# A change to a kernel

A Trainium2 kernel in raw Bass. Each change is traced through the code before it is run; then its result is given, and at the end why.

## The inputs

From the reference program:

~~~python
D_MODEL = 1024
BATCH = 1
SEQ = 1024
DEPTH = 1
DEC_BATCH = 8
DEC_SEQ = 4
PAST_LEN = 1024
PAGE_SIZE = 128
HEAD_DIM = 128
HEADS_PER_GROUP = 4
GROUP_WINDOWS = (128, 512, 2048)
GROUP_DILATIONS = (1, 4, 16)
N_GROUPS = 3
N_HEADS_A = N_GROUPS * HEADS_PER_GROUP
ATT_WIDTH = N_HEADS_A * HEAD_DIM
MERGE_WIDTH = HEADS_PER_GROUP * HEAD_DIM
ATT_SCALE = HEAD_DIM ** -0.5
LRU_WIDTH = D_MODEL
LRU_BLOCKS = 16
LRU_BLOCK = LRU_WIDTH // LRU_BLOCKS
CONV_WIDTH = 4
RG_C = 8.0
D_FF = 4 * D_MODEL
PLE_DIM = 256
REL_BUCKETS = 32
REL_MAX_DIST = 2048
NORM_EPS = 1e-6
NEG_INF = -1e30
SPLITS = (ATT_WIDTH, 2 * ATT_WIDTH, 3 * ATT_WIDTH, 3 * ATT_WIDTH + LRU_WIDTH,
          3 * ATT_WIDTH + 2 * LRU_WIDTH, 3 * ATT_WIDTH + 2 * LRU_WIDTH + D_MODEL)
IN_WIDTH = 3 * ATT_WIDTH + 2 * LRU_WIDTH + 2 * D_MODEL
kernel_name = 'dilated_swa_rglru_hybrid_step'
~~~

The reference program's inputs, by name, type and shape:

~~~text
x_prompt: float32 [1, 1024, 1024]
x_sample: float32 [8, 4, 1024]
p_prompt: float32 [1, 1, 1024, 256]
p_sample: float32 [1, 8, 4, 256]
cache_kv1: float32 [1, 8, 128, 2, 4, 128]
cache_kv2: float32 [1, 8, 512, 2, 4, 128]
cache_kv3: float32 [1, 8, 1024, 2, 4, 128]
state_conv: float32 [1, 8, 3, 1024]
state_lru: float32 [1, 8, 1024]
rel_bias: float32 [32, 12]
g_mix: float32 [1, 1024]
w_in: float32 [1, 1024, 8704]
g_q: float32 [1, 128]
g_k: float32 [1, 128]
w_oa: float32 [1, 512, 1024]
w_conv: float32 [1, 4, 1024]
b_conv: float32 [1, 1024]
w_rg_a: float32 [1, 16, 64, 64]
b_rg_a: float32 [1, 1024]
w_rg_i: float32 [1, 16, 64, 64]
b_rg_i: float32 [1, 1024]
lam: float32 [1, 1024]
w_ob: float32 [1, 1024, 1024]
w_o: float32 [1, 1024, 1024]
g_mlp: float32 [1, 1024]
w_up: float32 [1, 1024, 4096]
w_down: float32 [1, 4096, 1024]
g_ple: float32 [1, 1024]
w_ple_gate: float32 [1, 1024, 1024]
w_ple_in: float32 [1, 256, 1024]
~~~

## The kernel

This version passes the check below. Parts that the changes do not touch are left out, as marked.

~~~python
import math
from contextlib import ExitStack
import numpy as np
import concourse.bass as bass
from concourse import mybir
ALU = mybir.AluOpType
ACT = mybir.ActivationFunctionType
F32 = mybir.dt.float32
F32R = mybir.dt.float32r
AX_X = mybir.AxisListType.X
P = 128
D = 1024
KD = D // P
NP_ = 1024
DB, DS = 8, 4
NS = DB * DS
T = NP_ + NS
NCH = 3
CH = T // NCH
HD = 128
HG = 4
NG = 3
DIL = (1, 4, 16)
STRIDE = (1, 4, 8)
CK = (128, 128, 128)
CSLOT = (DB, NS, NS // 2)
NT = NP_ // P
TL = NT
# ... lines 29 to 49 left out
PKD = 2
PAIRS = 5
SLOTS = 9
# ... lines 53 to 84 left out
def build(nc, a):
    with ExitStack() as ctx:
        cursor = [16512]
        def alloc(name, shape, dt=F32):
            size = 4 * int(np.prod(shape[1:]))
            t = nc.alloc_sbuf_tensor_at(name, list(shape), dt, offset=cursor[0])
            cursor[0] += (size + 31) // 32 * 32
            return t
        ident_at = cursor[0]
        ident = alloc("ident", [P, P])
# ... lines 95 to 97 left out
        shared = dict(lam_tmp=alloc("lam_tmp", [P, 6, KD]), relb=alloc("relb", [BUCKETS + 1, NG * HG]))
        c_eps = alloc("c_eps", [P, 1])
        act_at = cursor[0]
        act_hi = alloc("act_hi", [P, KD, T], F32R)
        act_lo = alloc("act_lo", [P, KD, T], F32R)
        x_at = cursor[0]
        X = alloc("x_res", [P, KD, T])
        ring = (alloc("w_raw", [P, 2, KD, P]), alloc("w_hi", [P, 2, KD, P], F32R), alloc("w_lo", [P, 2, KD, P], F32R))
        phase_base = cursor[0]
        def sem(name):
            return ctx.enter_context(nc.semaphore(name))
        def vcol(name, k):
# ... lines 110 to 115 stand in the diff
        hid_dram = nc.dram_tensor("hid_dram", (NBLK, P, 7, 2, TH), F32, kind="Internal").ap()
        att_dram = nc.dram_tensor("att_dram", (HG + 1, P, T), F32, kind="Internal").ap()
# ... lines 118 to 124 stand in the diff
        for n in ("sel_loaded p_loaded wp_loaded vec_loaded const ident_done relb_done bias_psum bias_copied bias_stored table_stored "
                  "p_hi p_lo wp_hi wp_lo pin pev pe0_stored pe1_stored lam_a lam_v sq_x sum_x tot_x ln_x rs_x h h_hi h_lo").split():
            shared["S"][n] = sem("p_" + n)
        cursor[0] = phase_base
        attend = attention(nc, ctx, a, shared)
        cursor[0] = phase_base
# ... lines 131 to 158 left out
def prologue(nc, ctx, a, shared):
    sem, ident, ones, vec, clam, c_eps = \
        shared["sem"], shared["ident"], shared["ones"], shared["vec"], shared["clam"], shared["c_eps"]
    act_hi, act_lo, X, vcol, lt = shared["act_hi"], shared["act_lo"], shared["X"], shared["vcol"], shared["lam_tmp"]
    bias_dram, table_dram, pe_dram = shared["bias_dram"], shared["table_dram"], shared["pe_dram"]
# ... lines 164 to 166 left out
    S = shared["S"]
    x_loaded = [S[f"tile{k}_loaded"] for k in range(KD)]
    def placed(name, at, shape, dt=F32):
        return nc.alloc_sbuf_tensor_at(name, shape, dt, offset=at)
# ... lines 171 to 175 left out
    p_hi = placed("p_hi", shared["o_at"], [P, PKD, T], F32R)
    p_lo = placed("p_lo", shared["o_at"] + 2 * tile, [P, PKD, T], F32R)
    wp_hi = placed("wp_hi", shared["e_at"], [P, PKD, D], F32R)
    wp_lo = placed("wp_lo", shared["e_at"] + 4 * PKD * D, [P, PKD, D], F32R)
# ... lines 180 to 191 left out
    def sync(sp):
        def load_w(b):
            sp.dma_start(w_raw[:, b], a["w_qkv"][b]).then_inc(S[f"w{b}_loaded"], 16)
        def store_pe(m):
            sp.wait_ge(S["pev"], m + 1)
            sp.dma_start(pe_dram[m], stage[:, m % 2]).then_inc(S[f"pe{m % 2}_stored"], 16)
        def expand(g):
            for h in range(HG):
                row = bias_dram[g, h]
                src = bass.AP(row.tensor, row.offset, [[0, P], [1, TOEP]])
                sp.dma_start(table_dram[g, h], src).then_inc(S["table_stored"], 16)
# ... lines 203 to 213 left out
        sp.dma_start(shared["gqk"][:], a["g_qk"]).then_inc(S["once"], 16)
        sp.dma_start(shared["same_seq"][:], a["same_seq"]).then_inc(S["once"], 16)
        for g in range(NG):
            sp.wait_ge(S["bias_copied"], 2 * (g + 1))
            sp.dma_start(bias_dram[g], brow[:, g, :]).then_inc(S["bias_stored"], 16)
# ... lines 219 to 226 left out
    def gpsimd(pool):
# ... lines 228 to 231 left out
        pool.memset(ident[:], 0.0).then_inc(S["const"], 1)
# ... lines 233 to 235 left out
        for at, fill in ((shared["m_all"], 0.0), (shared["s_all"], 1.0), (shared["L"], 0.0)):
# ... lines 237 to 239 left out
    def scalar(act):
        def square(k):
# ... lines 242 to 244 left out
            act.activation(sq[:, k % 2], X[:, k], ACT.Square).then_inc(S["sq_x"], 1)
        def evict_pin(m):
# ... lines 247 to 249 left out
            act.activation(c3(stage[:, m % 2]), ps[m % 2][:, :, 0:CH], ACT.Copy).then_inc(S["pev"], 1)
# ... lines 251 to 256 left out
        def split_h(c, k):
            if (c, k) == (0, 0):
                act.wait_ge(S["bias_psum"], 2 * NG)
                act.wait_ge(S["p_lo"], PKD)
                act.wait_ge(S["wp_lo"], PKD)
            act.wait_ge(S["h"], KD * c + k + 1)
            act.activation(act_hi[:, k, part(c)], X[:, k, part(c)], ACT.Copy).then_inc(S["h_hi"], 1)
        act.preload_act_table_set("natural_log_exp_and_others")
        for k in range(PKD):
            act.wait_ge(S["p_loaded"], 16 * PKD)
            act.activation(p_hi[:, k], p_raw[:, k], ACT.Copy).then_inc(S["p_hi"], 1)
        for k in range(PKD):
            act.wait_ge(S["wp_loaded"], 16 * PKD)
            act.activation(wp_hi[:, k], wp_raw[:, k], ACT.Copy).then_inc(S["wp_hi"], 1)
# ... lines 271 to 277 left out
        act.activation(w_hi[:, 0], w_raw[:, 0], ACT.Copy).then_inc(S["whi"], 1)
# ... lines 279 to 301 left out
    def vector(dve):
        def add_square(k):
            dve.wait_ge(S["sq_x"], k + 1)
            if k == 1:
                dve.tensor_tensor(ssum[:], sq[:, 0], sq[:, 1], ALU.add).then_inc(S["sum_x"], 2)
            else:
                dve.wait_ge(S["sum_x"], k)
                dve.tensor_tensor(ssum[:], ssum[:], sq[:, k % 2], ALU.add).then_inc(S["sum_x"], 1)
        def scale_h(c, k):
            dve.wait_ge(S["rs_x"], c + 1)
            dve.scalar_tensor_tensor(out=X[:, k, part(c)], in0=X[:, k, part(c)], scalar=vcol("g_mix", k), in1=rstd[:, part(c)],
                                     op0=ALU.mult, op1=ALU.mult).then_inc(S["h"], 1)
# ... lines 314 to 342 left out
    def tensor(pe):
        def embed(m):
            s = m % 2
            if m == 0:
                pe.wait_ge(S["p_lo"], PKD)
                pe.wait_ge(S["wp_lo"], PKD)
# ... lines 349 to 381 left out
        pe.wait_ge(S["ln_x"], NCH)
    return dict(sync=sync, gpsimd=gpsimd, scalar=scalar, vector=vector, tensor=tensor)
def attention(nc, ctx, a, shared):
# ... lines 385 to 390 stand in the diff
    X, R = shared["X"], shared["R"]
    gqk = alloc("gqk", [P, 2])
    sq_at = shared["cursor"][0]
    sq = alloc("qk_sq", [P, 2, CH])
    sq_lo = nc.alloc_sbuf_tensor_at("qk_sq_lo", [P, 2, CH], F32R, offset=sq_at)
    rs_at = shared["cursor"][0]
    rs = alloc("qk_rs", [P, 2, CH])
    sq_hi = nc.alloc_sbuf_tensor_at("qk_sq_hi", [P, 2, CH], F32R, offset=rs_at)
    ones_r = alloc("ones_r", [P, P], F32R)
    lo_at = shared["cursor"][0]
    vT = alloc("v_t", [P, T])
    v = alloc("v_tok", [P, SLOTS, HD])
    kc_at = shared["cursor"][0]
    kc = alloc("kcache", [P, 2, 8, P])
    hi_at = shared["cursor"][0]
    qkt = [alloc(f"qkt{n}", [P, 2, T]) for n in range(2)]
    vc = [nc.alloc_sbuf_tensor_at(f"vcache{n}", [P, NS, HD], F32, offset=shared["x_at"] + n * (4 * KD * T - 4 * NS * HD)) for n in range(2)]
    bias = alloc("bias", [P, 2 * P])
    bias_s = alloc("bias_s", [NS, NS + P])
    bias_n = alloc("bias_n", [NS, DS])
    same_seq = alloc("same_seq", [NS, NS])
# ... lines 412 to 417 stand in the diff
    s_all = alloc("s_all", [P, NG * SLOTS])
    lse = alloc("lse", [P, NG * SLOTS])
    lse_row = alloc("lse_row", [NG * SLOTS, P])
    o_at = shared["cursor"][0]
    o0 = [alloc(f"o0_{n}", [P, T]) for n in range(2)]
    o1, o2 = alloc("o1", [P, T]), alloc("o2", [P, T])
# ... lines 424 to 429 stand in the diff
    att_lo = nc.alloc_sbuf_tensor_at("att_lo", [P, HG, T], F32R, offset=lo_at)
    shared.update(att_hi=att_hi, att_lo=att_lo, lo_at=lo_at, hi_at=hi_at, o_at=o_at, e_at=e_at, gqk=gqk, same_seq=same_seq,
                  m_all=m_all, s_all=s_all, L=L)
    assert hi_at - lo_at >= 4 * HG * T
    S = shared["S"]
    for n in ("w0_loaded w1_loaded whi wlo bias_loaded kc0_loaded kc1_loaded vc_loaded k_stored v_stored lse_stored e_loaded "
              "att_stored att_loaded att_hi att_lo once init2 initp proj sq_done ssum ln_done rs_done normed ones_done sq_hi_done sq_lo_done v_out vt_psum vt_done ga_out "
              "s_psum newb max_done nmax_done exp_done rcp_done p_norm pt_psum pt_ready o_psum o_ready new_used lt_ready "
# ... lines 438 to 446 stand in the diff
        return P if i < TL else NS
    def in_token_order(t, g):
        return t[:, 0:NP_] if g == 0 else t[:, 0:NP_].rearrange("p (r m) -> p m r", r=STRIDE[g])
# ... lines 450 to 460 left out
        at = c * CH // R
# ... lines 462 to 492 left out
    pN, pS, pPT = (shared["ps"][1][:, c] for c in range(NCH))
    pO, pX = (shared["pair"][:, c] for c in range(2))
    pLT, pSS, pLSE = pX[:, 0:NS], pX[0:NS, P:2 * P + NS], pX[0:NG * SLOTS, 384:512]
    def sync(sp):
# ... lines 497 to 502 left out
        def load_bias(s):
# ... lines 504 to 506 left out
            wait(sp, "max_done", PAIRS * s)
            hd = bias_dram[g, j]
            table = shared["table_dram"][g, j]
            table = bass.AP(table.tensor, table.offset + P - 1, [[TOEP - 1, P], [1, 2 * P]])
            sp.dma_start(bias[:], table).then_inc(S["bias_loaded"], 16)
            row = bass.AP(hd.tensor, hd.offset + TOEP, [[0, DB], [SB, DS], [1, DS]])
            sp.dma_start(bias_n[:], row).then_inc(S["bias_loaded"], 16)
            row = bass.AP(hd.tensor, hd.offset + TOEP + DS, [[0, DB], [SB, DS], [1, P]])
            sp.dma_start(bias_s[:, NS:NS + P], row).then_inc(S["bias_loaded"], 16)
        def load_cache(s, i):
            j, g = divmod(s, NG)
            if i < 4:
                n = CSLOT[g] // 4
                wait(sp, "kc_used", 4 * s + i - 1)
                sp.dma_start(kc[:, i % 2, 0:n, 0:CK[g]], a[f"kc{g}"][j, :, n * i:n * (i + 1)]).then_inc(S[f"kc{i % 2}_loaded"], 16)
            if i == 3:
                if s < 2:
# ... lines 524 to 529 stand in the diff
            t, done = (qkt[s % 2][:, 1], S["k_stored"]) if c == 0 else (vT, S["v_stored"])
            if c == 0:
                sp.wait_ge(S["normed"], 6 * (s + 1))
            else:
                sp.wait_ge(S["v_out"], 3 * (s + 1))
            if g == 0:
                sp.dma_start(a["kv0_t"][j, :, c], t[:, NP_ - P:T]).then_inc(done, 16)
            elif g == 1:
                sp.dma_start(a["kv1_t"][j, :, c], t[:, 0:NP_].rearrange("p (r n m) -> p r n m", r=4, n=2)[:, :, 1]).then_inc(done, 16)
                sp.dma_start(a["kv1_st"][j, :, c], t[:, NP_:T]).then_inc(done, 16)
            else:
# ... lines 541 to 555 stand in the diff
                    store_kv(cur, 1)
                    load_bias(cur)
                if i == 1 and g == 0 and j:
                    load_weights(j - 1)
                if i == 6 and g == 1 and 0 < j < HG:
                    wait(sp, "comb", j)
                    sp.dma_start(att_dram[j], o0[(j - 1) % 2][:]).then_inc(S["att_stored"], 16)
                if cur < NSTEP and i < 4:
# ... lines 564 to 566 left out
        def reload_heads():
            wait(sp, "o_psum", PAIRS * NSTEP)
            wait(sp, "v_stored", 16 * upto(A_K, NSTEP))
            wait(sp, "att_stored", 16 * (HG - 1))
            for j in range(HG - 1):
                sp.dma_start(att_raw[:, j], att_dram[j + 1]).then_inc(S["att_loaded"], 16)
        walk(body)
        wait(sp, "k_stored", 16 * upto(A_K, NSTEP))
        wait(sp, "v_stored", 16 * upto(A_K, NSTEP))
# ... lines 576 to 584 left out
    def scalar(act):
        def split_hi(b):
# ... lines 587 to 589 left out
            act.activation(w_hi[:, b % 2, 0:nk], w_raw[:, b % 2, 0:nk], ACT.Copy).then_inc(S["whi"], 1)
        def square(s, i):
            n = 6 * s + i
            act.wait_ge(S["proj"], SLOTS * s + i + 1)
# ... lines 594 to 597 left out
            act.activation(sq_hi[:, n % 2], sq[:, n % 2], ACT.Copy).then_inc(S["sq_hi_done"], 1)
        def inverse_rms(s, i):
# ... lines 600 to 602 left out
            act.activation(inv, pN[:, 0:CH], ACT.Ln, bias=c_eps[:], scale=1.0 / HD).then_inc(S["ln_done"], 1)
            act.wait_ge(S["ln_done"], n + 1)
            act.activation(inv, inv, ACT.Exp, scale=-0.5).then_inc(S["rs_done"], 1)
        def copy_v(s, i):
            c = i - 6
            act.wait_ge(S["proj"], SLOTS * s + i + 1)
# ... lines 609 to 614 left out
        def exps(s, p):
            g = s % NG
            act.wait_ge(S["nmax_done"], PAIRS * s + p + 1)
            for x, u in enumerate(pair_units(p)):
# ... lines 619 to 621 left out
                col = g * SLOTS + u
                ins = act.activation(l, l, ACT.Exp, bias=nmax[0:r, x:x + 1], accum_out=s_all[0:r, col:col + 1])
            ins.then_inc(S["exp_done"], 1)
        def copy_pt(s, p):
            g = s % NG
            n = PAIRS * s + p
            act.wait_ge(S["pt_psum"], n + 1)
            wait(act, "o_psum", n)
            if p < PAIRS - 1:
# ... lines 631 to 637 stand in the diff
            act.wait_ge(S["exp_done"], 15 * (jj + 1))
            wait(act, "lse_psum", jj)
            act.activation(lse[:], s_all[:], ACT.Ln).then_inc(S["lns"], 1)
        def weights(jj):
            act.wait_ge(S["sub"], 5 * (jj + 1))
            act.activation(e[:], e[:], ACT.Exp).then_inc(S["ex"], 1)
        def invert(jj):
            act.wait_ge(S["den"], jj + 1)
            act.activation(mx[:], mx[:], ACT.Ln).then_inc(S["den_ln"], 1)
            act.wait_ge(S["den_ln"], jj + 1)
            act.activation(mx[:], mx[:], ACT.Exp, scale=-1.0).then_inc(S["rec"], 1)
        def body(cur, nxt, i):
            core = cur is not None and cur < NSTEP
# ... lines 651 to 665 left out
            if cur is not None:
# ... lines 667 to 671 left out
                if core and i == 5:
                    act.wait_ge(S["kc_used"], 4 * (cur + 1))
                    wait(act, "s_psum", PAIRS * cur)
                    act.activation(lt_s[0:CK[g]], pLT[0:CK[g]], ACT.Copy).then_inc(S["lt_ready"], 1)
                if g == 0 and j and i == 0:
                    log_sums(j - 1)
                if g == 0 and j and i == 8:
                    weights(j - 1)
                if g == 1 and j and i == 2:
                    invert(j - 1)
        def copy_gate(s, i):
            m, c = divmod(SLOTS * (s - NSTEP) + i, NCH)
# ... lines 684 to 689 stand in the diff
                wait(act, "k_stored", 16 * upto(A_K, NSTEP))
                wait(act, "s_psum", PAIRS * NSTEP)
            if j < HG - 1:
                wait(act, "att_loaded", 16 * (HG - 1))
            else:
                wait(act, "comb", HG)
            src = att_raw[:, j] if j < HG - 1 else o0[j % 2][:]
            act.activation(att_hi[:, j], src, ACT.Copy).then_inc(S["att_hi"], 1)
# ... lines 698 to 701 left out
    def vector(dve):
# ... lines 703 to 730 left out
        def normalise(s, i):
            j, g = divmod(s, NG)
            kind, c = divmod(i, NCH)
# ... lines 734 to 738 left out
            if i == 0:
                wait(dve, "s_psum", PAIRS * (s - 1))
                wait(dve, "kc_used", 4 * (s - 1))
            if i == NCH:
                wait(dve, "k_stored", 16 * upto(A_K, max(s - 1, 0)))
            for dst, at in chunk_places(qkt[s % 2][:, kind], None, g, c):
                ins = dve.scalar_tensor_tensor(out=dst, in0=as_placed(pj[i % 3], at, g), scalar=gqk[:, kind:kind + 1],
                                               in1=as_placed(rs[:, n % 2], at, g), op0=ALU.mult, op1=ALU.mult)
# ... lines 747 to 754 stand in the diff
                ins = dve.tensor_copy(v[0:NS, TL], pPT[0:NS, 0:HD])
            ins.then_inc(S["vt_done"], 1)
        def scale_probs(s, p):
            g = s % NG
            n = PAIRS * s + p
            us = pair_units(p)
            r, col = rows(us[0]), g * SLOTS + us[0]
# ... lines 762 to 768 left out
            ins.then_inc(S["p_norm"], 1)
        def maxima(s, p):
            g = s % NG
            n = PAIRS * s + p
            us = pair_units(p)
            if p == 0:
                wait(dve, "bias_loaded", 16 * 3 * (s + 1))
                new = bias_s[:, 0:NS].rearrange("p (b t) -> p b t", t=DS)
                dve.tensor_tensor(new, bias_n[:].unsqueeze(1).to_broadcast([NS, DB, DS]),
                                  same_seq[:].rearrange("p (b t) -> p b t", t=DS), ALU.add).then_inc(S["newb"], 1)
# ... lines 779 to 784 stand in the diff
                r, nb = rows(u), keys(g, u)[1]
                if u == TL:
                    nk = NS + CK[g]
                    src, b = pSS[:, 0:nk], bias_s[:, 0:nk]
# ... lines 789 to 792 left out
                col = g * SLOTS + u
# ... lines 794 to 797 left out
            r, col = rows(us[0]), g * SLOTS + us[0]
            dve.tensor_scalar(nmax[0:r, 0:len(us)], m_all[0:r, col:col + len(us)], -1.0, None, ALU.mult).then_inc(S["nmax_done"], 1)
        def copy_out(s, p):
            j, g = divmod(s, NG)
            dve.wait_ge(S["o_psum"], PAIRS * s + p + 1)
            if p == 0 and g == 0:
# ... lines 804 to 809 stand in the diff
            dve.wait_ge(S["lse_psum"], jj + 1)
            wait(dve, "lse_stored", 16 * jj)
            dve.tensor_copy(lse_row[:], pLSE).then_inc(S["lse_copied"], 1)
        def over_groups(op, jj, g, done):
            src = e[:, 0] if g == 1 else mx
            if g == 2:
                dve.wait_ge(S["mx_a" if op == ALU.max else "den_a"], jj + 1)
            dve.tensor_tensor(shaped(mx, g, "token"), shaped(src, g, "token"), in_token_order(e[:, g], g), op)
            dve.tensor_tensor(mx[:, NP_:T], src[:, NP_:T], e[:, g, NP_:T], op).then_inc(S[done], 1)
        def max_lse(jj, g):
            dve.wait_ge(S["e_loaded"], 16 * (3 * (jj + 1)))
            over_groups(ALU.max, jj, g, ("mx_a", "mxd")[g - 1])
        def less_max(jj, g):
            dve.wait_ge(S["mxd"], jj + 1)
# ... lines 824 to 827 left out
                dve.tensor_tensor(eg, eg, in_group_order(mx, g), ALU.subtract).then_inc(S["sub"], 1)
                dve.tensor_tensor(e[:, g, NP_:T], e[:, g, NP_:T], mx[:, NP_:T], ALU.subtract).then_inc(S["sub"], 1)
        def denominators(jj, g):
            dve.wait_ge(S["ex"], jj + 1)
# ... lines 832 to 837 stand in the diff
            if part == 0:
                dve.wait_ge(S["prod"], 3 * (jj + 1))
                dve.wait_ge(S["rec"], jj + 1)
            g, done = ((1, "comb_a"), (2, "comb_b"))[part]
            dst, og = o0[jj % 2], o_of(jj, g)
            dve.tensor_tensor(shaped(dst, g, "token"), shaped(dst, g, "token"), in_token_order(og, g), ALU.add)
            dve.tensor_tensor(dst[:, NP_:T], dst[:, NP_:T], og[:, NP_:T], ALU.add).then_inc(S[done], 1)
            dve.wait_ge(S[done], jj + 1)
            if part == 1:
                dve.tensor_tensor(dst[:], dst[:], mx[:], ALU.mult).then_inc(S["comb"], 1)
        def split_head(j):
            dve.wait_ge(S["att_hi"], j + 1)
            if j == HG - 1:
                wait(dve, "o_psum", PAIRS * NSTEP)
            src = att_raw[:, j] if j < HG - 1 else o0[j % 2][:]
            dve.tensor_tensor(att_lo[:, j], src, att_hi[:, j].bitcast(F32), ALU.subtract).then_inc(S["att_lo"], 1)
        def body(cur, nxt, i):
            core = cur is not None and cur < NSTEP
# ... lines 856 to 865 left out
            if core and i < 3:
                copy_values(cur, i)
            if cur is not None:
                if core and 0 <= i - 2 < PAIRS:
                    maxima(cur, i - 2)
                if core and 0 <= i - 4 < PAIRS - 1:
# ... lines 872 to 877 stand in the diff
                if g == 0 and j and i == 1:
                    lse_rows(j - 1)
                if g == 0 and j:
# ... lines 881 to 896 left out
        wait(dve, "once", 16 * 2)
        dve.tensor_scalar(gqk[:, 0:1], gqk[:, 0:1], SCALE, None, ALU.mult).then_inc(S["init2"], 1)
# ... lines 899 to 902 left out
    def tensor(pe):
# ... lines 904 to 936 left out
        def transpose_values(s, t):
            pe.wait_ge(S["v_out"], 3 * (s + 1))
            wait(pe, "pt_ready", PAIRS * s)
# ... lines 940 to 962 left out
        def cached_logits(s, pc):
            j, g = divmod(s, NG)
            pe.wait_ge(S[f"kc{pc % 2}_loaded"], 16 * (2 * s + pc // 2 + 1))
            if pc == 0:
                pe.wait_ge(S["normed"], 6 * (s + 1))
                wait(pe, "max_done", PAIRS * s)
# ... lines 969 to 971 left out
            for c in range(n):
                at = 8 * pc + c * w
                ins = pe.matmul(pLT[0:CK[g], at:at + w], kc[:, pc % 2, c, 0:CK[g]], qkt[s % 2][:, 0, NP_ + at:NP_ + at + w],
                                start=True, stop=True)
            ins.then_inc(S["kc_used"], 1)
        def transpose_probs(s, p):
            g = s % NG
            n = PAIRS * s + p
            pe.wait_ge(S["p_norm"], n + 1)
# ... lines 981 to 988 stand in the diff
            ins.then_inc(S["pt_psum"], 1)
        def values(s, p):
            g = s % NG
            n = PAIRS * s + p
            pe.wait_ge(S["pt_ready"], n + 1)
            wait(pe, "o_ready", n)
            for at, (x, u, b, key, nb) in enumerate(blocks(g, p)):
                ins = pe.matmul(pO[:, x * P:(x + 1) * P], v[:, key], pt[:, at], start=b == 0, stop=b == nb - 1)
            ins.then_inc(S["o_psum"], 1)
        def sample_values(s, part):
            g = s % NG
            n = PAIRS * s + PAIRS - 1
# ... lines 1001 to 1009 stand in the diff
                ins = pe.matmul(pO[:, c * w:(c + 1) * w], vc[s % 2][0:CK[g], c], pt[0:CK[g], 0, c * w:(c + 1) * w],
                                start=False, stop=True, skip_group_check=True)
            if part == 3:
                ins.then_inc(S["o_psum"], 1)
        def lse_transpose(jj):
            pe.wait_ge(S["lse_done"], jj + 1)
            pe.wait_ge(S["max_done"], 15 * (jj + 1))
            pe.transpose(pLSE, lse[:], ident[:]).then_inc(S["lse_psum"], 1)
        def body(cur, nxt, i):
            core = cur is not None and cur < NSTEP
            project(nxt, i, lagged(cur, nxt, i, 2))
            if core and i < 3:
# ... lines 1022 to 1057 left out
        self.at = {p: n for n, p in enumerate(self.order)}
        assert len(self.order) == NPIECE
        self.slot, self.free, holder, count = [], [], [-1] * 8, [0, 0]
# ... lines 1061 to 1070 left out
        at = -1
# ... lines 1072 to 1092 left out
        self.at = {p: n for n, p in enumerate(self.order)}
        self.slot, self.before, count = {}, {}, [0, 0]
# ... lines 1095 to 1107 left out
def dense(nc, ctx, a, shared):
    cursor = shared["cursor"]
    alloc, sem, ones, vec, clam, c_eps, vcol = \
        shared["alloc"], shared["sem"], shared["ones"], shared["vec"], shared["clam"], shared["c_eps"], shared["vcol"]
    act_hi, act_lo, att_dram, act_at = shared["act_hi"], shared["act_lo"], shared["att_dram"], shared["act_at"]
# ... lines 1113 to 1149 left out
    def placed(name, at, shape, dt=F32):
        return nc.alloc_sbuf_tensor_at(name, shape, dt, offset=at)
# ... lines 1152 to 1160 left out
             enumerate((spare_at, shared["x_at"], shared["x_at"] + 4 * tile))]
    hraw = placed("hid_raw", spare_at, [P, 4, T])
    ring_at = shared["x_at"] + KD * tile
# ... lines 1164 to 1184 left out
    at, slot, before, block, done = R.at, R.slot, R.before, R.block, R.done
    S = shared["S"]
# ... lines 1187 to 1196 left out
        S[n] = sem("d_" + n)
# ... lines 1198 to 1208 left out
    def since(name, n):
        return S[name], again[name][1] + n if name in again else n
    def wait(eng, name, n):
        if n > 0:
            eng.wait_ge(S[name], n)
    def wait_evicted(eng, name, m):
        p = (name, m)
        eng.wait_ge(S[f"ev{slot[p]}"], before[p] + 1)
# ... lines 1217 to 1234 left out
        at = {2: 6, 7: 0, 4: 0}.get(m, 4 - 2 * (r % 2))
# ... lines 1236 to 1249 left out
    def wait_stored(eng, r, parts):
        name, before_it = stored(r)
        for part in parts:
            eng.wait_ge(*since(name + part, before_it + 16))
    def operand(n, j):
        o = HORDER[j][0]
        at = 2 * (n % 2)
# ... lines 1257 to 1266 left out
    def sync(sp):
# ... lines 1268 to 1332 left out
        def feed():
# ... lines 1334 to 1360 left out
            for k in range(KD):
                sp.dma_start(pe_out[k][:], shared["pe_dram"][k]).then_inc(S[f"tile{k}_loaded"], 16)
# ... lines 1363 to 1393 left out
    def tensor(pe):
        def product(name, m, hi, lo, ready=None, aside=False):
# ... lines 1396 to 1401 left out
            if (name, m) == ("ao", 0):
                pe.wait_ge(S["pt_ready"], PAIRS * HG * NG)
                pe.wait_ge(S["max_done"], PAIRS * HG * NG)
                pe.wait_ge(S["o_ready"], PAIRS * HG * NG)
# ... lines 1406 to 1426 left out
        def sample_sums():
            pe.wait_ge(S["ln"], 3)
            pe.matmul(pair[:, 0, 0:NS], ones[:], ssq3[:, NP_:T], start=True, stop=True).then_inc(S["tot_s"], 1)
# ... lines 1430 to 1511 left out
    def scalar(act):
        def split_hi(b):
# ... lines 1514 to 1524 left out
            act.activation(weights(b)[0][:, 0:nk], w_raw[:, s, 0:nk], ACT.Copy).then_inc(S["whi"], 1)
# ... lines 1526 to 1536 left out
        def save_rows(m):
# ... lines 1538 to 1541 left out
            act.activation(seq(so[:, y, 3:27]), xcat_s[:, :, DS:DS + 3], ACT.Copy).then_inc(S["rows"], 1)
        def split_gates(m):
# ... lines 1544 to 1546 left out
            act.activation(g_hi[:], g_raw[:], ACT.Copy).then_inc(S["ghi"], 1)
        def split_conv(m):
# ... lines 1549 to 1551 left out
            act.activation(xc_hi[:], xc[:], ACT.Copy).then_inc(S["xc_hi"], 1)
# ... lines 1553 to 1560 left out
        def gate_i(m):
            wait(act, "bd", m)
            act.wait_ge(S["mm"], done("ri", m))
            act.activation(ra[:, NP_:T], ps[slot["ri", m]][:, 0, CH:CH + NS], ACT.Sigmoid, bias=prm(m, 1, 2)).then_inc(S["sig_s"], 1)
# ... lines 1565 to 1607 left out
        def operand_hi(o, k):
# ... lines 1609 to 1614 left out
            act.activation(oh[o][:, k], src, ACT.Copy).then_inc(S["op_hi"], 1)
        def piece_hi(n):
# ... lines 1617 to 1626 left out
            act.activation(hi, src, ACT.Copy).then_inc(S["whi_p"], 1)
        def copy_chain(r, m):
            act.wait_ge(S["strip"], U.done(r, m))
            if r >= NPAIR:
                wait_stored(act, NPAIR - 2 + (r - NPAIR) // 2, ("", "b"))
                act.activation(c2(residual(r, m)), chain(r, m), ACT.Copy).then_inc(S[f"e{m}"], 1)
# ... lines 1633 to 1640 left out
            act.activation(c2(staged(r)[:, {1: 1, 6: 2, 7: 3, 3: 0}[m]]), chain(r, m), ACT.Copy).then_inc(S[f"e{m}"], 1)
# ... lines 1642 to 1646 left out
        def hidden_hi(n, j):
# ... lines 1648 to 1650 left out
            act.activation(operand(n, j)[0], k2(hraw[:, c % 3]), ACT.Copy).then_inc(S["hid_hi"], 1)
        def gate_hi(r, x):
# ... lines 1653 to 1662 left out
            act.activation(h3_hi[m][:], X[:, m], ACT.Copy, scale=vcol("g_ple", m)).then_inc(S["b_hi"], 1)
# ... lines 1664 to 1678 left out
        def inverse_rms3():
# ... lines 1680 to 1682 left out
            act.activation(rstd3[:, NP_:T], pair[:, 0, 0:NS], ACT.Ln, bias=c_eps[:], scale=1.0 / D).then_inc(S["ln"], 1)
# ... lines 1684 to 1801 left out
    def gpsimd(pool):
# ... lines 1803 to 1807 left out
        def add_squares(m):
# ... lines 1809 to 1812 left out
            else:
                pool.tensor_tensor(G[1][:], G[1][:], G[0][:] if m < KD - 1 else sq_last[:], ALU.add).then_inc(S["ssq"], 1)
        def add_gate_squares(m):
            pool.wait_ge(S["sqr"], KD + m + 1)
            pool.wait_ge(S["ssq"], KD + m - 1)
            pool.tensor_tensor(ssq3[:], ssq3[:], sq3[m][:], ALU.add).then_inc(S["ssq"], 1)
# ... lines 1819 to 1822 left out
        def weight_sums(r):
# ... lines 1824 to 1828 left out
            pool.tensor_tensor(W[:, 0], A[:, 2], A[:, 3], ALU.add).then_inc(S["wsum"], 1)
# ... lines 1830 to 1875 left out
    def vector(dve):
        def gate_lo(r, x):
# ... lines 1878 to 1881 left out
            dve.scalar_tensor_tensor(out=h3_lo[m][:], in0=X[:, m], scalar=vcol("g_ple", m), in1=h3_hi[m][:].bitcast(F32),
                                     op0=ALU.mult, op1=ALU.subtract).then_inc(S["b_lo"], 1)
        def add_gate_squares(m):
            dve.wait_ge(S["sqr"], KD + m + 1)
            dve.wait_ge(S["ssq"], KD + m - 1)
            dve.tensor_tensor(ssq3[:], ssq3[:], sq3[m][:], ALU.add).then_inc(S["ssq"], 1)
        def add_x2(k, r):
# ... lines 1889 to 1895 left out
            dve.tensor_tensor(X[:, k], X[:, k], hraw[:, 3], ALU.add).then_inc(S["x2_added"], 1)
# ... lines 1897 to 1918 left out
        def weight_sums(r):
# ... lines 1920 to 1929 left out
            dve.tensor_tensor(W[:, 0], A[:, 2], A[:, 3], ALU.add).then_inc(S["wsum"], 1)
# ... lines 1931 to 1938 left out
        def add_chain(r, m):
# ... lines 1940 to 1943 left out
            dve.tensor_tensor(dst, dst, chain(r, m), ALU.add).then_inc(S[f"e{m}"], 1)
        def add_residual(r, m):
# ... lines 1946 to 1955 left out
            dve.tensor_tensor(dst, dst, chain(r, m), ALU.add).then_inc(S[f"e{m}"], 1)
        def relu_hidden(r):
# ... lines 1958 to 1960 left out
            dve.scalar_tensor_tensor(out=h[:, 1], in0=h[:, 1], scalar=0.0, in1=G[3][:, 0:TH], op0=ALU.max, op1=ALU.mult).then_inc(S["relu"], 1)
            dve.wait_ge(*since("e3", r + 1))
            dve.scalar_tensor_tensor(out=h[:, 0], in0=h[:, 0], scalar=0.0, in1=G[3][:, TH:T], op0=ALU.max, op1=ALU.mult).then_inc(S["relu"], 1)
            dve.wait_ge(*since("e4", r + 1))
            dve.wait_ge(*since("e5", r + 1))
            dve.scalar_tensor_tensor(out=h[:, 2:4], in0=h[:, 2:4], scalar=0.0, in1=k2(G[3][:]), op0=ALU.max, op1=ALU.mult).then_inc(S["relu"], 1)
# ... lines 1967 to 2016 left out
        def finish(m):
# ... lines 2018 to 2020 left out
            dve.tensor_tensor(g[:], g[:], pe_out[m][:], ALU.mult).then_inc(S["gp"], 1)
            dve.wait_ge(S["gp"], m + 1)
            dve.tensor_tensor(X[:, m], X[:, m], g[:], ALU.add).then_inc(S["y"], 1)
        def finish_last(m):
# ... lines 2025 to 2028 left out
            for c in range(NCH):
                dve.tensor_tensor(g[:, parts[c]], ps[slot["gt", m]][:, c, 0:CH], rstd3[:, parts[c]], ALU.mult).then_inc(S["gl"], 1)
            for c in range(NCH):
                dve.wait_ge(S["sg"], m + c + 1)
                dve.tensor_tensor(g[:, parts[c]], g[:, parts[c]], pe_out[m][:, parts[c]], ALU.mult).then_inc(S["gp"], 1)
                dve.wait_ge(S["gp"], m + c + 1)
                dve.tensor_tensor(X[:, m, parts[c]], X[:, m, parts[c]], g[:, parts[c]], ALU.add).then_inc(S["y"], 1)
        def conv(m):
# ... lines 2037 to 2043 left out
            dve.tensor_scalar(seq(xc[:, NP_:T]), xcat_s[:, :, 0:DS], w[:, 0:1], b, ALU.mult, ALU.add).then_inc(S["cv"], 1)
            for j in range(1, 4):
# ... lines 2046 to 2048 left out
                dve.scalar_tensor_tensor(out=seq(xc[:, NP_:T]), in0=xcat_s[:, :, j:j + DS], scalar=w[:, j:j + 1],
                                         in1=seq(xc[:, NP_:T]), op0=ALU.mult, op1=ALU.add).then_inc(S["cv"], 1)
        def decay(m):
# ... lines 2052 to 2055 left out
            dve.tensor_scalar(lb[:], ra[:], clam[:, m:m + 1], None, ALU.mult).then_inc(S["la"], 1)
            wait_evicted(dve, "ri", m)
            dve.tensor_tensor(ri[:], ri[:], xc[:], ALU.mult).then_inc(S["ix"], 1)
            dve.wait_ge(S["ex_a"], m + 1)
            dve.tensor_tensor(ra[:], la[:], la[:], ALU.mult).then_inc(S["asq"], 1)
            dve.wait_ge(S["asq"], m + 1)
            dve.wait_ge(S["th"], m + 1)
            dve.scalar_tensor_tensor(out=ra[:], in0=ra[:], scalar=1.0, in1=lb[:], op0=ALU.add, op1=ALU.mult).then_inc(S["qd"], 1)
            first = seq(la[:, NP_:T])[:, :, 0]
            dve.tensor_tensor(tmp8[:], first, prm(m, 31, 39), ALU.mult).then_inc(S["h0m"], 1)
        def recur(m):
# ... lines 2067 to 2070 left out
            dve.tensor_tensor(lb[:], lb[:], ri[:], ALU.mult).then_inc(S["bd"], 1)
# ... lines 2072 to 2074 left out
            dve.tensor_tensor(b0, b0, tmp8[:], ALU.add).then_inc(S["h0a"], 1)
# ... lines 2076 to 2079 left out
            dve.tensor_tensor_scan(lh[:], la[:], lb[:], 0.0, ALU.mult, ALU.add).then_inc(S["scan"], 1)
            dve.wait_ge(S["scan"], m + 1)
            wait_evicted(dve, "yb", m)
            dve.tensor_tensor(Z[:, m], lh[:], gel[y][:], ALU.mult).then_inc(S["z"], 1)
# ... lines 2084 to 2092 left out
        for name, m in R.order:
# ... lines 2094 to 2111 left out
            elif name == "bo":
# ... lines 2113 to 2118 left out
                dve.tensor_tensor(X[:, m], X[:, m], g[:], ALU.add).then_inc(S["u"], 1)
# ... lines 2120 to 2160 left out
def layout(i):
# ... lines 2162 to 2169 left out
    att = 3 * NG * HG * HD
    qkv = w_in[:, :att].reshape(KD, P, 3, NG, HG, HD)
    out["w_qkv"] = qkv.transpose(4, 3, 2, 1, 0, 5).reshape(HG * NG * 3, P, KD, HD)
    for g, dil in enumerate(DIL):
        c = i[f"cache_kv{g + 1}"][0]
        if g == 0:
            c = c[:, None]
        else:
# ... lines 2178 to 2184 stand in the diff
    out.update(w_ga=ga, w_xb=xb, w_yb=yb, w_gb=gb, w_ao=tiles(i["w_oa"][0]), w_bo=tiles(i["w_ob"][0]), w_wo=tiles(i["w_o"][0]),
               w_us=up, w_ds=down, w_gt=tiles(i["w_ple_gate"][0]),
               w_pin=i["w_ple_in"][0].reshape(PKD, P, D))
    gates = np.zeros((KD, P, 2, P), np.float32)
# ... lines 2189 to 2202 left out
    outs.update(kv0_t=(HG, P, 2, P + NS), kv1_t=(HG, P, 2, 4, P), kv1_st=(HG, P, 2, NS), kv2_t=(HG, P, 2, T))
# ... lines 2204 to 2218 left out
~~~

## The check

Each version is built for the chip and then run in the instruction-level simulator with its race detector on. The run must end, and the outputs must be finite and agree with the reference within bounds. A version can fail by a data race, a semaphore race, a deadlock, NaN or inf, wrong values, a read of memory that it has not written, or a refusal by the build. The simulator fills memory that was never written with NaN and refuses most reads of bytes that still belong to an earlier tile.

## Change 1, to the kernel above

~~~diff
--- before.py
+++ after.py
@@ -110,6 +110,7 @@
             return vec[:, VEC[name] + k:VEC[name] + k + 1]
         bias_dram = nc.dram_tensor("bias_dram", (NG, HG, TB), F32, kind="Internal").ap()
         table_dram = nc.dram_tensor("table_dram", (NG, HG, P, TOEP), F32, kind="Internal").ap()
+        probs_dram = nc.dram_tensor("probs_dram", (NS, P), F32, kind="Internal").ap()
         lse_dram = nc.dram_tensor("lse_dram", (NG * SLOTS, P), F32, kind="Internal").ap()
         pe_dram = nc.dram_tensor("pe_dram", (KD, P, T), F32, kind="Internal").ap()
         x2_dram = nc.dram_tensor("x2_dram", (KD, P, T), F32, kind="Internal").ap()
@@ -118,7 +119,7 @@
         shared.update(
             cursor=cursor, alloc=alloc, sem=sem, vcol=vcol, ident=ident, ident_at=ident_at, ones=ones, vec=vec, clam=clam,
             c_eps=c_eps, act_at=act_at, act_hi=act_hi, act_lo=act_lo, X=X, x_at=x_at, ring=ring, S={}, R=Products(),
-            bias_dram=bias_dram, table_dram=table_dram, lse_dram=lse_dram, att_dram=att_dram, pe_dram=pe_dram,
+            bias_dram=bias_dram, table_dram=table_dram, lse_dram=lse_dram, probs_dram=probs_dram, att_dram=att_dram, pe_dram=pe_dram,
             x2_dram=x2_dram, hid_dram=hid_dram)
         psum = ctx.enter_context(nc.psum_tensor("ps", [P, 8, 512], F32))
         shared["psum"], shared["ps"], shared["pair"] = psum, (psum[:, 0:3], psum[:, 3:6]), psum[:, 6:8]
@@ -385,6 +386,7 @@
     alloc, sem, ident, ones = shared["alloc"], shared["sem"], shared["ident"], shared["ones"]
     act_hi, act_lo, c_eps = shared["act_hi"], shared["act_lo"], shared["c_eps"]
     bias_dram, lse_dram, att_dram = shared["bias_dram"], shared["lse_dram"], shared["att_dram"]
+    probs_dram = shared["probs_dram"]
     NSTEP = HG * NG
     LAST = NSTEP + 2
     w_raw, w_hi, w_lo = shared["ring"]
@@ -412,6 +414,7 @@
     lt_s = alloc("lt_s", [P, NS])
     L = alloc("L", [P, 2, 2, 2 * P])
     pt = alloc("pt", [P, 4, P])
+    vals = alloc("vals", [P, NS])
     nmax = alloc("nmax", [P, 2])
     rsum = alloc("rsum", [P, 2])
     m_all = alloc("m_all", [P, NG * SLOTS])
@@ -424,6 +427,8 @@
     e_at = shared["cursor"][0]
     e = alloc("e_bc", [P, NG, T])
     mx = alloc("mx", [P, T])
+    probs = nc.alloc_sbuf_tensor_at("probs_bc", [P, NS, P], F32, offset=e_at)
+    assert shared["cursor"][0] - e_at >= 4 * NS * P
     assert shared["cursor"][0] <= 229344, shared["cursor"][0]
     att_hi = nc.alloc_sbuf_tensor_at("att_hi", [P, HG, T], F32R, offset=hi_at)
     att_raw = nc.alloc_sbuf_tensor_at("att_raw", [P, HG, T], F32, offset=lo_at)
@@ -438,9 +443,14 @@
               "kc_used lns lse_done lse_psum lse_copied mx_a mxd sub ex prod den_a den den_ln rec comb_a comb_b "
               "comb").split():
         S[n] = sem("at_" + n)
+    earlier = {"probs_stored": ("once", 32), "probs_loaded": ("wp_lo", PKD), "vals_prod": ("p_hi", PKD), "vals_sum": ("wp_hi", PKD),
+               "vals_done": ("sq_x", KD)}
+    S.update({n: S[old] for n, (old, count) in earlier.items()})
+    def since(name, n):
+        return S[name], earlier[name][1] + n
     def wait(eng, name, n):
         if n > 0:
-            eng.wait_ge(S[name], n)
+            eng.wait_ge(*since(name, n)) if name in earlier else eng.wait_ge(S[name], n)
     def o_of(j, g):
         return (o0[j % 2], o1, o2)[g]
     def rows(i):
@@ -524,6 +534,8 @@
                     sp.wait_ge(S["h_hi"], NCH * KD)
                     sp.wait_ge(S["h_lo"], NCH * KD)
                 wait(sp, "o_psum", PAIRS * (s - 1))
+                if g == 0:
+                    wait(sp, "vals_done", j)
                 sp.dma_start(vc[s % 2][0:CK[g], 0:CSLOT[g]], a[f"vc{g}"][j]).then_inc(S["vc_loaded"], 16)
         def store_kv(s, c):
             j, g = divmod(s, NG)
@@ -541,15 +553,31 @@
                 sp.dma_start(a["kv2_t"][j, :, c], t[:, 0:T]).then_inc(done, 16)
         def load_weights(jj):
             sp.wait_ge(S["lse_copied"], jj + 1)
+            sp.wait_ge(*since("vals_done", jj + 1))
             sp.dma_start(lse_dram, lse_row[:]).then_inc(S["lse_stored"], 16)
             sp.wait_ge(S["lse_stored"], 16 * (jj + 1))
             for g in range(NG):
                 sp.dma_start(e[:, g], bass.AP(lse_dram.tensor, lse_dram.offset + g * SLOTS * P, [[0, P], [1, T]])).then_inc(S["e_loaded"], 16)
+        def store_probs(s):
+            wait(sp, "p_norm", PAIRS * (s + 1))
+            wait(sp, "probs_loaded", 16 * (s // NG))
+            sp.dma_start(probs_dram, L[0:NS, 0, 0, NS:NS + P]).then_inc(S["probs_stored"], 16)
+        def load_probs(s):
+            j = s // NG
+            wait(sp, "probs_stored", 16 * (j + 1))
+            wait(sp, "comb", j)
+            wait(sp, "vals_done", j)
+            sp.dma_start(probs[:].rearrange("p s k -> p (s k)"),
+                         bass.AP(probs_dram.tensor, probs_dram.offset, [[0, P], [1, NS * P]])).then_inc(S["probs_loaded"], 16)
         def body(cur, nxt, i):
             if i % 3 == 0:
                 load_w(3 * nxt + i // 3 + 2)
             if cur is not None:
                 j, g = divmod(cur, NG)
+                if cur < NSTEP and g == 2 and i == 0:
+                    load_probs(cur - 1)
+                if cur < NSTEP and g == 1 and i == SLOTS - 1:
+                    store_probs(cur)
                 if cur == NSTEP and i == 2:
                     reload_heads()
                 if i == 0 and cur < NSTEP:
@@ -631,7 +659,8 @@
                 nb = len(blocks(g, p))
                 ins = act.activation(pt[:, 0:nb], pPT[:, 0:nb * P].rearrange("p (b q) -> p b q", q=P), ACT.Copy)
             else:
-                act.activation(pt[0:CK[g], 0, 0:NS], pPT[0:CK[g], 0:NS], ACT.Copy)
+                if g != 1:
+                    act.activation(pt[0:CK[g], 0, 0:NS], pPT[0:CK[g], 0:NS], ACT.Copy)
                 ins = act.activation(pt[0:NS, 1, 0:NS], pPT[0:NS, P:P + NS], ACT.Copy)
             ins.then_inc(S["pt_ready"], 1)
         def log_sums(jj):
@@ -684,6 +713,7 @@
             act.wait_ge(S["proj"], SLOTS * s + i + 1)
             if m >= KD // 2:
                 act.wait_ge(S["o_psum"], PAIRS * NSTEP)
+                act.wait_ge(*since("vals_done", HG))
             act.activation(X[:, m, c * CH:(c + 1) * CH], pj[i % 3][:, 0:CH], ACT.Copy).then_inc(S["ga_out"], 1)
         def split_head(j):
             if j == 0:
@@ -747,8 +777,11 @@
             ins.then_inc(S["normed"], 1)
         def copy_values(s, t):
             dve.wait_ge(S["vt_psum"], 3 * s + t + 1)
-            wait(dve, "o_psum", PAIRS * s - 1)
-            wait(dve, "new_used", s)
+            if s and (s - 1) % NG == 1:
+                wait(dve, "o_psum", PAIRS * s)
+            else:
+                wait(dve, "o_psum", PAIRS * s - 1)
+                wait(dve, "new_used", s - (s + 1) // NG)
             if t < 2:
                 ins = dve.tensor_copy(v[:, 4 * t:4 * t + 4], pPT[:, 0:4 * P].rearrange("p (b d) -> p b d", d=HD))
             else:
@@ -779,6 +812,8 @@
                 dve.wait_ge(S["newb"], s + 1)
             dve.wait_ge(S["s_psum"], n + 1)
             wait(dve, "pt_psum", PAIRS * s if p == 0 else n - 1)
+            if p == 0 and g == 2:
+                wait(dve, "probs_stored", 16 * (s // NG + 1))
             wait(dve, "exp_done", n)
             dve.memset(nmax[:], 0.0)
             for x, u in enumerate(us):
@@ -804,6 +839,20 @@
                 wait(dve, "att_stored", 16 * (j - 1))
             w = 2 * P if p < PAIRS - 1 else NS
             dve.tensor_copy(o_of(j, g)[:, p * 2 * P:p * 2 * P + w], pO[:, 0:w]).then_inc(S["o_ready"], 1)
+        def cached_values(s, q):
+            j = s // NG
+            at = slice(q * NS // 4, (q + 1) * NS // 4)
+            if q == 0:
+                dve.wait_ge(*since("probs_loaded", 16 * (j + 1)))
+                dve.wait_ge(S["vc_loaded"], 16 * (s + 1))
+                wait(dve, "vals_done", j)
+            dve.tensor_tensor(probs[:, at], probs[:, at], vc[s % 2][:, at], ALU.mult).then_inc(S["vals_prod"], 1)
+            dve.wait_ge(*since("vals_prod", 4 * j + q + 1))
+            dve.reduce_sum(vals[:, at], probs[:, at], AX_X).then_inc(S["vals_sum"], 1)
+            if q == 3:
+                dve.wait_ge(*since("vals_sum", 4 * (j + 1)))
+                dve.wait_ge(S["o_ready"], PAIRS * (s + 1))
+                dve.tensor_tensor(o1[:, NP_:T], o1[:, NP_:T], vals[:], ALU.add).then_inc(S["vals_done"], 1)
         def lse_rows(jj):
             dve.wait_ge(S["lns"], jj + 1)
             dve.tensor_tensor(lse[:], lse[:], m_all[:], ALU.add).then_inc(S["lse_done"], 1)
@@ -832,6 +881,8 @@
             over_groups(ALU.add, jj, g, ("den_a", "den")[g - 1])
         def weigh(jj, g):
             dve.wait_ge(S["ex"], jj + 1)
+            if g == 1:
+                dve.wait_ge(*since("vals_done", jj + 1))
             dst = o_of(jj, g)
             dve.tensor_tensor(dst[:], dst[:], e[:, g], ALU.mult).then_inc(S["prod"], 1)
         def combine(jj, part):
@@ -872,6 +923,8 @@
                     copy_out(cur, i - 4)
                 if 1 <= cur <= NSTEP and i == 3:
                     copy_out(cur - 1, PAIRS - 1)
+                if core and cur % NG == 2 and 4 <= i < 8:
+                    cached_values(cur - 1, i - 4)
                 if cur == NSTEP and i in (5, 6, 7):
                     split_head(i - 5)
                 j, g = divmod(cur, NG)
@@ -981,8 +1034,9 @@
             wait(pe, "pt_ready", n)
             pe.wait_ge(S["vt_done"], 3 * (s + 1))
             if p == PAIRS - 1:
-                pe.transpose(pPT[0:NS, P:2 * P], L[:, p % 2, 0, 0:NS], ident[:])
-                ins = pe.transpose(pPT[0:CK[g], 0:P], L[:, p % 2, 0, NS:NS + CK[g]], ident[:])
+                ins = pe.transpose(pPT[0:NS, P:2 * P], L[:, p % 2, 0, 0:NS], ident[:])
+                if g != 1:
+                    ins = pe.transpose(pPT[0:CK[g], 0:P], L[:, p % 2, 0, NS:NS + CK[g]], ident[:])
             else:
                 for at, (x, u, b, key, nb) in enumerate(blocks(g, p)):
                     ins = pe.transpose(pPT[:, at * P:(at + 1) * P], L[:, p % 2, x, b * P:(b + 1) * P], ident[:])
@@ -1001,9 +1055,14 @@
             if part == 0:
                 pe.wait_ge(S["pt_ready"], n + 1)
                 pe.wait_ge(S["o_ready"], n)
+                if g == 1:
+                    pe.matmul(pO[:, 0:NS], v[0:NS, TL], pt[0:NS, 1, 0:NS], start=True, stop=True).then_inc(S["o_psum"], 1)
+                    return
                 pe.wait_ge(S["vc_loaded"], 16 * (s + 1))
                 pe.matmul(pO[:, 0:NS], v[0:NS, TL], pt[0:NS, 1, 0:NS], start=True, stop=False,
                           skip_group_check=True).then_inc(S["new_used"], 1)
+            if g == 1:
+                return
             w = NS // CSLOT[g]
             quarter = CSLOT[g] // 4
             for c in range(part * quarter, (part + 1) * quarter):
@@ -2178,7 +2237,7 @@
             c = c.reshape(DB, c.shape[1] // dil, dil, 2, HG, HD)[:, :, 0:DS].transpose(0, 2, 1, 3, 4, 5)
         c = c.reshape(CSLOT[g], CK[g], 2, HG, HD)
         out[f"kc{g}"] = c[:, :, 0].transpose(2, 3, 0, 1)
-        out[f"vc{g}"] = c[:, :, 1].transpose(2, 1, 0, 3)
+        out[f"vc{g}"] = c[:, :, 1].transpose((2, 3, 0, 1) if g == 1 else (2, 1, 0, 3))
     xb, yb, ga, gb = (tiles(w_in[:, att + D * n:att + D * (n + 1)]) for n in range(4))
     up = i["w_up"][0].reshape(4, 2, P, NPAIR, 2, P).transpose(3, 2, 4, 1, 0, 5).reshape(NPAIR, P, 4, 4, P)
     down = i["w_down"][0].reshape(NBLK, 2, 2, P, NDP, 2, P).transpose(0, 4, 3, 5, 2, 1, 6).reshape(NBLK * NDP, P, 4, 2, P)
~~~

### Trace

1. The hunks in order.
   - `probs_dram` (NS, P) is added and shared.
   - `vals` [P, 32] is allocated; `probs` is placed over `e` and `mx` at `e_at`.
   - `earlier` maps five new names onto used semaphores with bases.
   - `load_cache` waits `vals_done` for g == 0; `load_weights` waits `vals_done`.
   - `store_probs` and `load_probs` join the sync queue.
   - `copy_pt` and `transpose_probs` skip the cached block for g == 1.
   - `copy_gate` waits `vals_done` for `m >= KD // 2`.
   - `copy_values` changes its `o_psum` and `new_used` waits; `maxima` waits `probs_stored`.
   - `cached_values` is added on VectorE at i = 4..7 of the g == 2 step; `weigh` waits `vals_done`.
   - `sample_values` for g == 1 keeps only the new-key matmul.
   - The layout of `vc1` becomes (HG, HD, CSLOT, CK).

2. Space. `probs` needs 32*128*4 = 16384 bytes; `e` plus `mx` hold 12672 + 4224 = 16896, so the first assert holds. The attention allocations sum to 82944 bytes before the change. The base 16512, ident and ones (512 each), clam 32, lam_tmp 192, relb 64 and c_eps 32 make 17856 (ones and clam sizes inferred). act, X and ring add 67584 + 33792 + 24576 = 125952. That is 226752 plus `vec`; with the 128 bytes of `vals`, 2464 remain for `vec`, whose width is left out. A few 8-column vectors fit.

3. Semaphore bases. `once` receives gqk and same_seq, 32. `p_hi` and `wp_hi` each get PKD = 2; `sq_x` gets 8. `wp_lo` is waited for at PKD. At j = 0, probs_stored waits 48, probs_loaded 18, vals_prod 3..6, vals_sum 6 and vals_done 9. At j = 3 they are 96, 66, 15..18, 18 and 12. The visible prologue waits use the base values and are passed before attention's later work. The Trainium skill's DMA page advises a dedicated DMA semaphore that is 0 at first DMA use; `wp_lo` starts at 2 here, which is a departure, though the visible arithmetic is consistent. Whether `again` in dense maps these names too is in left-out lines.

4. Are the values right? For g == 1 the slot count is 32 and w = 1, so slot n belongs to query n. `c[:, :, 1]` is (slot, key, head, dim), and (2,3,0,1) gives (head, dim, slot, key) = [128, 32, 128] per head, filling `vc`. L row n, columns 32..159, holds the normalised cached probabilities of query n. p = 4 uses L slot 0, as `store_probs` reads. The product summed over keys gives [dim, query], the layout of `o1[:, NP_:T]`. The arithmetic agrees.

5. Is L overwritten before the store? The next use of L slot 0 is pair 0 of the g == 2 step, and `maxima` waits `probs_stored` there. `probs_dram` is rewritten only after `probs_loaded` of 16*j. Both close.

6. Does `probs` clash with `e` and `mx`? `load_probs` waits `comb` of j, the last reader of `mx` for head j-1, and `load_weights` waits `vals_done` of jj+1 before refilling `e`. The prologue's wp_hi/wp_lo share e_at; `probs_stored` at step 1 follows `p_norm` of 10, which follows PE work after embedding. Closed.

7. Counts of `new_used`: non-g1 steps before s are 1 for s = 1, 2 for s = 3 and 3 for s = 4; s - (s+1)//3 gives 1, 2, 3. For s = 2, 5, 8, 11 the wait is `o_psum` 5s. It is incremented by the same part-0 matmul position as `new_used` was before, so no new cycle appears. `load_probs` at g == 2, i = 0 needs `comb` j, already required by the att store at g == 1, i = 6.

8. VectorE chain: each quarter waits `vals_prod`, the last waits `vals_sum` and `o_ready`, and the next head waits `vals_done` before writing `vals`. These same-engine reads have their semaphores.

9. Who overwrites `vc` while VectorE still reads it? Reading has moved from PE to `cached_values(cur - 1, i - 4)`, one step later. For loads: vc slot s%2 of a g == 1 step is refilled at s+2, a g == 0 step, which waits `vals_done` j. Closed for s = 1, 4 and 7.

10. For the last g == 1 step, s = 10, no refill comes, yet `vc[0]` lies at x_at, bytes 0..16384 of X. `vc[1]` starts at 33792 - 16384 = 17408. `copy_gate` writes `X[:, m, ...]`; m = 4 starts at 16896, so m >= 4 touches only `vc[1]`, and m = 0..3 touch `vc[0]`. The new wait sits under `if m >= KD // 2`, which guards the other buffer. For m < 4 the function waits only for `proj`.

11. When does that write happen? During cur = 11, nxt = 12, `divmod(i, 3)` gives m = 0, 1, 2 for i = 0..8. The read is cur = 11, i = 4..7. Quarter 0 covers bytes 0..4096, which m = 0 (gate pieces 0, 1, 2) overwrites; quarter 1 covers 4096..8192, hit mainly by m = 1 (pieces 3, 4, 5); quarter 2 is hit mainly by m = 2 (pieces 6, 7, 8).

12. Could a lag save it? Projections rotate through `pj[i % 3]`, so a gate copy can trail its projection by fewer than three pieces. Piece 0 must then be evicted before piece 3 is projected, ahead of VectorE's i = 4 work. Thus X data replaces part of `vc[0]` before it is read. For pieces near i = 4..8, ScalarE and VectorE touch the same bytes at about the same time. ScalarE's visible waits there are `proj`, `nmax_done`, `pt_psum`, `o_psum`, `kc_used` and `s_psum`; none follows `cached_values`' product on VectorE, which is issued after `maxima` and `copy_out` in the same trip. The exact ScalarE placement is in left-out lines, but no printed wait names `vals_done` or `vals_prod` for m < 4.

13. Was the old reader safe? PE's reads of `vc[0]` for s = 10 finish before `copy_out(10, 4)` at i = 3. The new reads end at i = 7, so that earlier ordering does not cover them.

14. Weighing: the layout, counts and `probs` reuse hold. The fault is `vc[0]` at s = 10, read by VectorE while ScalarE's `copy_gate` writes X tiles 0..2 with nothing ordering the two. With the race detector on, this is expected as a data race first; wrong values in head 3's sample columns would stand behind it.

Verdict before the run: it fails with a data race (chance of passing: 8 in 100).

### Result

The version read memory that it had not written, or went out of bounds.

~~~text
RuntimeError: Attempt to read data for sbuf tensor vcache0_73 (id: 30) accessed memory that's potentially conflicting with
  - x_res_58 (line 90, 
~~~

## Trying a fix

Steps 10 to 13 found it. The message, cut after "(line 90,", names `vcache0_73` (id 30) as read and `x_res_58` as conflicting: `cached_values(10, q)` reads `vc[0]` where `copy_gate` tiles 0..2 write. Waiting there for m = 0 would deadlock, so placement must change.

~~~diff
--- before.py
+++ after.py
@@ -407,5 +407,7 @@
     hi_at = shared["cursor"][0]
     qkt = [alloc(f"qkt{n}", [P, 2, T]) for n in range(2)]
-    vc = [nc.alloc_sbuf_tensor_at(f"vcache{n}", [P, NS, HD], F32, offset=shared["x_at"] + n * (4 * KD * T - 4 * NS * HD)) for n in range(2)]
+    vc_at = (0, 4 * KD * T - 4 * HD * (CSLOT[1] + CSLOT[2]), 4 * KD * T - 4 * HD * CSLOT[2])
+    assert 4 * HD * CSLOT[0] <= 4 * 2 * T <= vc_at[1]
+    vc = [nc.alloc_sbuf_tensor_at(f"vcache{n}", [P, CSLOT[n], HD], F32, offset=shared["x_at"] + vc_at[n]) for n in range(NG)]
     bias = alloc("bias", [P, 2 * P])
     bias_s = alloc("bias_s", [NS, NS + P])
@@ -537,5 +539,6 @@
                 if g == 0:
                     wait(sp, "vals_done", j)
-                sp.dma_start(vc[s % 2][0:CK[g], 0:CSLOT[g]], a[f"vc{g}"][j]).then_inc(S["vc_loaded"], 16)
+                wait(sp, "vc_loaded", 16 * s)
+                sp.dma_start(vc[g][0:CK[g], 0:CSLOT[g]], a[f"vc{g}"][j]).then_inc(S["vc_loaded"], 16)
         def store_kv(s, c):
             j, g = divmod(s, NG)
@@ -714,4 +717,7 @@
             if m >= KD // 2:
                 act.wait_ge(S["o_psum"], PAIRS * NSTEP)
+            if m == 2:
+                act.wait_ge(*since("vals_prod", 4 * (HG - 1) + 1))
+            elif m > 2:
                 act.wait_ge(*since("vals_done", HG))
             act.activation(X[:, m, c * CH:(c + 1) * CH], pj[i % 3][:, 0:CH], ACT.Copy).then_inc(S["ga_out"], 1)
@@ -847,5 +853,5 @@
                 dve.wait_ge(S["vc_loaded"], 16 * (s + 1))
                 wait(dve, "vals_done", j)
-            dve.tensor_tensor(probs[:, at], probs[:, at], vc[s % 2][:, at], ALU.mult).then_inc(S["vals_prod"], 1)
+            dve.tensor_tensor(probs[:, at], probs[:, at], vc[1][:, at], ALU.mult).then_inc(S["vals_prod"], 1)
             dve.wait_ge(*since("vals_prod", 4 * j + q + 1))
             dve.reduce_sum(vals[:, at], probs[:, at], AX_X).then_inc(S["vals_sum"], 1)
@@ -1067,5 +1073,5 @@
             quarter = CSLOT[g] // 4
             for c in range(part * quarter, (part + 1) * quarter):
-                ins = pe.matmul(pO[:, c * w:(c + 1) * w], vc[s % 2][0:CK[g], c], pt[0:CK[g], 0, c * w:(c + 1) * w],
+                ins = pe.matmul(pO[:, c * w:(c + 1) * w], vc[g][0:CK[g], c], pt[0:CK[g], 0, c * w:(c + 1) * w],
                                 start=False, stop=True, skip_group_check=True)
             if part == 3:
~~~

One buffer per group covers bytes 0..4096, 9216..25600 and 25600..33792 of `X`. Tiles 0 and 1 end at 8448, below group 1; tile 2 meets only quarter 0 and waits for its product; later tiles wait `vals_done`. The `vc_loaded` wait keeps a later load's increments from counting towards VectorE's wait. No space is added. The risks are a cycle through ScalarE's left-out order at tile 2, and faults in dense that the first one hid. Chance of passing: 73 in 100.

The patched version passed the check.

The run confirms that the new placement and waits pass the check; the patched version was not run on a chip. It cures the fault by moving the cached values clear of tiles 0 and 1 and ordering later tiles behind the reads. "would deadlock" rests on left-out issue order: likely, not shown. The added `vc_loaded` wait, which no run tested alone, makes each `vc` load wait for the one before it; whether the version needed it rests on left-out lines.

## Why change 1 failed

Bytes shared by two tensors may be rewritten only after the last read of the old contents. That follows from the code's addresses and the check's ownership rule. Before the change the last reader of `vc[0]` was PE, and its order through `proj` likely protected tiles 0 to 3; the `o_psum` wait covered tiles 4 to 7.

A chip would be harmed: the Trainium skill's overview page, "Trainium Architecture — The Big Picture", says that engines synchronise only through semaphores, so gate values could be multiplied as cached values.

The trace in hindsight. Steps 10 to 13 reached the cause; step 14 misnamed how it fails. It says "with nothing ordering the two" and forecasts a race, yet step 12 had found that "Piece 0 must then be evicted before piece 3 is projected, ahead of VectorE's i = 4 work". If the write comes first, quarter 0 reads bytes that X tile 0 now holds. The check text comes close to that case: it "refuses most reads of bytes that still belong to an earlier tile"; here the bytes belong to another tensor. The printed `pj[i % 3]` rotation and the check text favoured the refusal, although later quarters may also be unordered.

Step 12's "none follows `cached_values`' product" is too strong across trips. `maxima` for pair 3 runs on VectorE at i = 5, after quarter 0's product at i = 4, so ScalarE's `nmax_done` wait for that pair does follow it. That wait comes too late to protect tile 0.

Step 13 credits `copy_out(10, 4)` with the old safety, but `copy_gate` never waits for `o_ready`. Step 3's departure, a DMA on `wp_lo` starting at 2, remains in the patched version.

To carry over. When a read of an aliased buffer moves to another engine or to a later step, compute the byte range of each buffer and the tiles written over it, and check that the new wait guards those tiles. If the overwrite is ordered first, expect the ownership refusal before a race.
